# A change to a kernel

A Trainium2 kernel in Tile for eight cores. Each change is traced through the code before it is run; then its result is given, and at the end why.

## The inputs

From the reference program:

~~~python
D_MODEL = 1024
BATCH = 1
SEQ = 1024
DEPTH = 1
D_MIX = D_MODEL
D_HGRN = D_MIX // 2
D_CONV = D_MIX - D_HGRN
HGRN_HEAD_DIM = 128
HGRN_HEADS = D_HGRN // HGRN_HEAD_DIM
CHUNK = 64
CONV_WIDTH = 31
CONV_PAD = CONV_WIDTH // 2
N_IN = 5 * D_HGRN + 2 * D_CONV
PEER_HEADS = 8
PEER_KEYS = 128
PEER_EXPERTS = PEER_KEYS * PEER_KEYS
PEER_TOPK = 16
PEER_DKEY = 256
PEER_HALF = PEER_DKEY // 2
PEER_BLOCK = 128
EPS = 1e-6
kernel_name = 'hgrn2_conformer_peer_hybrid_encoder'
_drawn_inputs = setup_float32
def setup_float32(seed: int = 0) -> dict:
    key = jax.random.key(0)
    ks = jax.random.split(key, 24)
    nrm = jax.random.normal
    f32 = jnp.float32
    Dm = D_MODEL
    return {
        'x': nrm(ks[0], (BATCH, SEQ, Dm), f32),
        'c': nrm(ks[1], (BATCH, Dm), f32),
        'ada_w': nrm(ks[2], (DEPTH, Dm, 6 * Dm), f32) * (0.5 * Dm ** -0.5),
        'ada_b': nrm(ks[3], (DEPTH, 6 * Dm), f32) * 0.02,
        'norm_mix_g': 1.0 + 0.05 * nrm(ks[4], (DEPTH, Dm), f32),
        'w_in': nrm(ks[5], (DEPTH, Dm, N_IN), f32) * Dm ** -0.5,
        'lb_gamma_fwd': 0.1 * nrm(ks[6], (DEPTH + 1, D_HGRN), f32),
        'lb_gamma_bwd': 0.1 * nrm(ks[7], (DEPTH + 1, D_HGRN), f32),
        'hgrn_norm_g': 1.0 + 0.05 * nrm(ks[8], (DEPTH, D_HGRN), f32),
        'conv_w': nrm(ks[9], (DEPTH, CONV_WIDTH, D_CONV), f32) * CONV_WIDTH ** -0.5,
        'conv_b': 0.02 * nrm(ks[10], (DEPTH, D_CONV), f32),
        'conv_ln_g': 1.0 + 0.05 * nrm(ks[11], (DEPTH, D_CONV), f32),
        'conv_ln_b': 0.02 * nrm(ks[12], (DEPTH, D_CONV), f32),
        'w_out': nrm(ks[13], (DEPTH, D_MIX, Dm), f32) * D_MIX ** -0.5,
        'norm_ffn_g': 1.0 + 0.05 * nrm(ks[14], (DEPTH, Dm), f32),
        'peer_wq': nrm(ks[15], (DEPTH, Dm, PEER_HEADS * PEER_DKEY), f32) * Dm ** -0.5,
        'peer_keys1': nrm(ks[16], (DEPTH, PEER_KEYS, PEER_HALF), f32) * PEER_HALF ** -0.5,
        'peer_keys2': nrm(ks[17], (DEPTH, PEER_KEYS, PEER_HALF), f32) * PEER_HALF ** -0.5,
        'peer_u': nrm(ks[18], (DEPTH, PEER_EXPERTS, Dm), f32) * Dm ** -0.5,
        'peer_v': nrm(ks[19], (DEPTH, PEER_EXPERTS, Dm), f32),
        'final_ada_w': nrm(ks[20], (Dm, 2 * Dm), f32) * (0.5 * Dm ** -0.5),
        'final_ada_b': 0.02 * nrm(ks[21], (2 * Dm,), f32),
        'final_norm_g': 1.0 + 0.05 * nrm(ks[22], (Dm,), f32),
    }
def setup_float32(seed=0):
    import zlib
    import numpy as np
    out = dict(_drawn_inputs(seed))
    spreads = {}
    factors = {'norm_mix_g': 2.798,
     'lb_gamma_fwd': 8.0,
     'lb_gamma_bwd': 8.0,
     'hgrn_norm_g': 3.813,
     'conv_b': 16.163,
     'conv_ln_g': 11.946,
     'conv_ln_b': 29.683,
     'norm_ffn_g': 3.073}
    for name, (base, spread) in spreads.items():
        noise = np.random.default_rng([zlib.crc32(name.encode()), seed]).standard_normal(out[name].shape)
        drawn = base * np.exp(spread * noise) if base else spread * noise
        out[name] = __import__('jax').numpy.asarray(drawn.astype(out[name].dtype))
    for name, factor in factors.items():
        out[name] = (out[name] * factor).astype(out[name].dtype)
    return out
def setup_inputs():
    return {k: jnp.asarray(v).astype(jnp.bfloat16) for k, v in setup_float32(0).items()}
~~~

## The kernel

This version passes the check below. Parts that the changes do not touch are left out, as marked.

~~~python
import numpy as np
import concourse.bass as bass
import concourse.tile as tile
from concourse import mybir
from concourse.kernels.custom_comms.mesh import tile_mesh_einops_device
F32 = mybir.dt.float32
BF = mybir.dt.bfloat16
I32 = mybir.dt.int32
ALU = mybir.AluOpType
ACT = mybir.ActivationFunctionType
AX = mybir.AxisListType
ALL = ("core_a", "core_b", "hbm")
RG = [list(range(8))]
# ... lines 14 to 26 left out
def kernel(tc, ins, outs):
# ... lines 28 to 52 left out
    sel_d = nc.inline_tensor(sel_np, "sel_c")
    cm_d = nc.inline_tensor(cm_np, "cmask_c")
# ... lines 55 to 57 left out
    wq = ins["peer_wq"][0]
# ... lines 59 to 61 left out
    es = ExitStack()
    with es:
        persist = es.enter_context(tc.sbuf_pool(name="persist", bufs=1))
        psA = es.enter_context(tc.psum_pool(name="psA", bufs=1))
        psT = es.enter_context(tc.psum_pool(name="psT", bufs=2))
        def pa(name):
# ... lines 68 to 73 stand in the diff
        sel = persist.tile([128, 8, 128], BF, name="sel")
        ones = persist.tile([128, 128], BF, name="ones")
        nc.vector.memset(ones[:], 1.0)
        epsb = persist.tile([128, 1], F32, name="epsb")
# ... lines 78 to 81 left out
        h2h = persist.tile([128, 1024], BF, name="h2h")
        h2l = persist.tile([128, 1024], BF, name="h2l")
        g2bc = persist.tile([128, 1024], BF, name="g2bc")
        gfbc = persist.tile([128, 1024], BF, name="gfbc")
        fshbc = persist.tile([128, 1024], BF, name="fshbc")
# ... lines 87 to 92 stand in the diff
        def rsqrt(dst, src):
            n, w = src.shape
            nc.gpsimd.tensor_scalar(dst, src, EPS, None, ALU.add)
            nc.gpsimd.tensor_tensor(dst, dst, mhalf[0:n, 0:w], ALU.pow)
        def rsqrt_act(dst, src):
            n = src.shape[0]
            nc.scalar.activation(dst, src, ACT.Ln, bias=epsb[0:n])
            nc.scalar.activation(dst, dst, ACT.Exp, scale=-0.5)
# ... lines 101 to 104 left out
        veca = fp.tile([8, 128], BF, name="veca")
        vecb = fp.tile([12, 128], BF, name="vecb")
# ... lines 107 to 115 stand in the diff
            nc.sync.dma_start(out=adaw[:, a * 4:(a + 1) * 4, :],
                              in_=ada_w[a * 512:(a + 1) * 512, :].rearrange("(k p) c -> p k c", p=128))
        nc.sync.dma_start(out=fadaw[:], in_=fada_w.rearrange("(k p) c -> p k c", p=128))
        for a in range(4):
            nc.sync.dma_start(out=xs[:, 2 * a:2 * a + 2, :], in_=xv[:, 2 * a:2 * a + 2, :])
        wh = fp.tile([128, 3, 8, 128], BF, name="wh", tag="wh")
        for j, off in ((1, pid * 128 + 512), (0, head * 128), (2, head * 128 + 1536)):
            nc.sync.dma_start(out=wh[:, j, :, :], in_=w_in[:, bass.ds(off, 128)].rearrange("(k p) c -> p k c", p=128))
        xo = fp.tile([128, 1024], BF, name="xo")
        nc.sync.dma_start(out=xo[:], in_=x[bass.ds(pid * 128, 128), :])
        xh = fp.tile([32, 1024], BF, name="xh")
        nc.sync.dma_start(out=xh[0:16, :], in_=x[bass.ds((pid * 128 + 1008) % 1024, 16), :])
        nc.sync.dma_start(out=xh[16:32, :], in_=x[bass.ds((pid * 128 + 128) % 1024, 16), :])
        nc.gpsimd.affine_select(out=ident[:], in_=ones[:], pattern=[[-1, 128]], compare_op=ALU.is_equal, fill=0.0,
                                base=0, channel_multiplier=1)
# ... lines 131 to 135 left out
        nc.gpsimd.dma_start(out=cw[:], in_=ins["conv_w"][0].rearrange("w (k p) -> (w k) p", p=128))
        vload(nc.gpsimd, vecb, 0, ins["norm_mix_g"][0], 8)
# ... lines 138 to 145 stand in the diff
        nc.scalar.activation(csig[:], colc[:], ACT.Sigmoid)
        cact = fp.tile([128, 8], BF, name="cact")
# ... lines 148 to 150 left out
        ps = pa("mv")
        for j in range(6):
            for k in range(8):
                nc.tensor.matmul(ps[:, j:j + 1], lhsT=adaw[:, k, j * 128:(j + 1) * 128], rhs=cact[:, k:k + 1],
                                 start=(k == 0), stop=(k == 7))
        for j in range(2):
# ... lines 157 to 163 stand in the diff
        gath = persist.tile([128, 8, 8], F32, name="gath")
# ... lines 165 to 175 stand in the diff
        for i in range(8):
            nc.scalar.activation(junk[:], xs[:, i, :], ACT.Square, scale=1.0 / 32, accum_out=ssx[:, i:i + 1])
        def xscale(i):
            rsqrt(rsx[:, i:i + 1], ssx[:, i:i + 1])
            nc.vector.tensor_scalar(xs[:, i, :], xs[:, i, :], rsx[:, i:i + 1], None, ALU.mult)
        xscale(0)
        for i in range(8):
            if i < 7:
                xscale(i + 1)
            tp = pt("tpx")
            for k in range(8):
                nc.tensor.transpose(tp[:, k * 128:(k + 1) * 128], xs[:, i, k * 128:(k + 1) * 128], perm[:])
            eng = nc.scalar.copy if i >= 6 else nc.vector.tensor_copy
# ... lines 189 to 215 stand in the diff
        nc.vector.tensor_sub(lbd[:, 0:1], col[:, 8:9], col[:, 9:10])
        nc.vector.tensor_sub(lbd[:, 1:2], col[:, 10:11], col[:, 11:12])
        nc.vector.tensor_sub(lbd[:, 2:3], lbd[:, 1:2], lbd[:, 0:1])
        nc.vector.scalar_tensor_tensor(lbd[:, 3:4], lbd[:, 2:3], flags[:, 0:1], lbd[:, 0:1], ALU.mult, ALU.add)
# ... lines 220 to 232 left out
        wzq = fp.tile([128, 2, 8, 128], BF, name="wzq", tag="bb")
        wv = fp.tile([128, 8, 128], BF, name="wv", tag="e4")
        for k in range(8):
            if k % 2:
# ... lines 237 to 243 stand in the diff
        wc = wgc[:, :, 512:1536]
        un0 = persist.tile([128, 4, 1024], BF, name="un0", tag="ws")
        nc.sync.dma_start(out=un0[:], in_=ins["peer_u"][0][0:512, :].rearrange("(c p) d -> p c d", p=128))
        bz = fp.tile([128, 4], F32, name="bz")
        bv = fp.tile([128, 128], F32, name="bv")
        ps = pa("pb1")
# ... lines 250 to 261 left out
        vv = fp.tile([128, 8, 128], BF, name="vv", tag="r4")
        kf = fp.tile([128, 1024], BF, name="kf", tag="r5")
        logf = fp.tile([128, 1024], F32, name="logf", tag="h2")
        HS = [slice(0, 512), slice(512, 1024)]
        for hf in range(2):
# ... lines 267 to 272 left out
        for hf in range(2):
            nc.scalar.activation(logf[:, HS[hf]], sg[:, HS[hf]], ACT.Ln, scale=omlb[:], bias=lb[:])
        nc.scalar.preload_act_table_set("exp_and_others")
        bb = fp.tile([128, 1024], F32, name="bb", tag="bb2")
        for hf in range(2):
            ps = pa("pq")
            for k in range(8):
                nc.tensor.matmul(ps[:], lhsT=wzq[:, 0, k, :], rhs=xT[:, k, HS[hf]], start=(k == 0), stop=(k == 7))
            nc.scalar.activation(qz[:, HS[hf]], ps[:], ACT.Tanh, scale=0.5, bias=bz[:, 2:3])
            nc.vector.tensor_tensor_scan(bb[:, HS[hf]], smask[:], logf[:, HS[hf]], 0.0, ALU.mult, ALU.add)
            nc.vector.tensor_scalar(qz[:, HS[hf]], qz[:, HS[hf]], 0.5, 0.5, ALU.mult, ALU.add)
# ... lines 284 to 289 stand in the diff
                for k in range(8):
                    nc.tensor.matmul(ps[:, i * 128:(i + 1) * 128],
                                     lhsT=xT[:, k, (hf * 4 + i) * 128:(hf * 4 + i + 1) * 128],
# ... lines 293 to 305 stand in the diff
            for k in range(8):
                nc.tensor.transpose(tp[:, k * 128:(k + 1) * 128], xn[:, k * 128:(k + 1) * 128], ident[:])
            xn = fp2.tile([128, 1024], BF, name="xn")
            nc.vector.tensor_scalar(xn[0:32, :], xh[:], sso[0:32, 3:4], None, ALU.mult)
            th = pt("tph")
# ... lines 311 to 321 left out
        e1 = fp.tile([128, 1024], BF, name="e1")
        e2 = fp.tile([128, 1024], BF, name="e2")
        e3 = fp.tile([128, 1024], BF, name="e3")
# ... lines 325 to 327 left out
        qr, kr, qe, ku = e1, e2, e3, e4
        an = fp.tile([128, 16], F32, name="an")
# ... lines 330 to 345 stand in the diff
            nc.vector.tensor_tensor(bm[:, N, :], b3[:, N, :], b3[:, N, 31:32].broadcast_to([128, 8, 64]), ALU.subtract)
            nc.scalar.activation(e4[:, H], blf[:, H], ACT.Exp)
            nc.scalar.activation(an[:, N], b3[:, N, 63], ACT.Exp)
            nc.scalar.activation(e1[:, H], bmf[:, H], ACT.Exp)
            nc.scalar.activation(e2[:, H], bmf[:, H], ACT.Exp, scale=-1.0)
            nc.scalar.activation(e3[:, H], bb[:, H], ACT.Exp)
            nc.vector.tensor_mul(ku[:, H], kf[:, H], e4[:, H])
# ... lines 353 to 369 stand in the diff
            nc.gpsimd.tensor_copy(zz[:, 2, N, 32:64], qr3[:, N, 32:64])
# ... lines 371 to 392 stand in the diff
                nc.tensor.matmul(ps[:, i * 128:(i + 1) * 128], lhsT=kr1,
                                 rhs=qr[:, t * 128:(t + 1) * 128], start=True, stop=False)
                nc.tensor.matmul(ps[:, i * 128:(i + 1) * 128], lhsT=kr2, rhs=qr2, start=False, stop=True)
# ... lines 396 to 408 stand in the diff
                (nc.vector.tensor_copy if i % 2 else nc.scalar.copy)(
                    osend[:, bass.ds(dirn * (7 - 2 * t) + t, 1), :].rearrange("p a t -> p (a t)"), ps[:, i * 128:(i + 1) * 128])
        sgate = fp.tile([128, 4, 128], F32, name="sgate")
# ... lines 412 to 418 stand in the diff
                for k in range(8):
                    nc.tensor.matmul(ps[:, m * 128:(m + 1) * 128], lhsT=wg[:, k, m * 128:(m + 1) * 128],
                                     rhs=hoT[:, k, 16:144], start=(k == 0), stop=(k == 7))
            nc.scalar.activation(gs[:], ps[:].rearrange("p (m t) -> p m t", m=4), ACT.Tanh, scale=0.5)
            nc.vector.tensor_scalar(gs[:], gs[:], 0.5, 0.5, ALU.mult, ALU.add)
# ... lines 424 to 426 left out
        def conv_in(m):
            pz = pa("pca")
            for k in range(8):
                nc.tensor.matmul(pz[:, 160:320], lhsT=wc[:, k, 512 + m * 128:512 + (m + 1) * 128],
                                 rhs=hoT[:, k, :], start=(k == 0), stop=(k == 7))
            for k in range(8):
                nc.tensor.matmul(pz[:, 0:160], lhsT=wc[:, k, m * 128:(m + 1) * 128],
                                 rhs=hoT[:, k, :], start=(k == 0), stop=(k == 7))
            csg = fp2.tile([128, 160], F32, name="csg")
            nc.scalar.activation(csg[:], pz[:, 160:320], ACT.Tanh, scale=0.5)
            nc.vector.tensor_scalar(csg[:], csg[:], 0.5, 0.5, ALU.mult, ALU.add)
            nc.vector.tensor_tensor(hc[:, m, :], pz[:, 0:160], csg[:], ALU.mult)
            nc.vector.tensor_scalar(hc[:, m, 0:16], hc[:, m, 0:16], flags[:, 1:2], None, ALU.mult)
            nc.vector.tensor_scalar(hc[:, m, 144:160], hc[:, m, 144:160], flags[:, 2:3], None, ALU.mult)
        def conv(m):
            pc = pa("pcv")
            for w in range(31):
                nc.tensor.matmul(pc[:, 0:128], lhsT=dgs[m // 2][:, m % 2, w, :], rhs=hc[:, m, w + 1:w + 129],
# ... lines 445 to 518 stand in the diff
                for kk in range(4):
                    dg = fp2.tile([128, 128], BF, name="dg")
                    nc.vector.tensor_scalar(dg[:], ident[:], src[:, hf * 4 + kk:hf * 4 + kk + 1], None, ALU.mult)
                    nc.tensor.matmul(ps[:, kk * 128:(kk + 1) * 128], lhsT=ones[:], rhs=dg[:], start=True, stop=True)
                nc.scalar.copy(dst[:, hf * 512:(hf + 1) * 512], ps[:])
        g1bc = fp.tile([128, 1024], BF, name="g1bc", tag="e4")
        spread(g1bc, modC[:, 16:24])
# ... lines 526 to 549 stand in the diff
        nc.vector.tensor_scalar(hnb[:], h2[:], ss2[:, 3:4], None, ALU.mult)
        tp = pt("th2")
        for k in range(8):
            nc.tensor.transpose(tp[:, k * 128:(k + 1) * 128], hnb[:, k * 128:(k + 1) * 128], ident[:])
        for k in range(8):
            tk = tp[:, k * 128:(k + 1) * 128].rearrange("p (h t) -> p h t", h=2)
            if k % 2:
# ... lines 557 to 566 stand in the diff
            for j in range(4):
                m = m4 * 4 + j
                for k in range(8):
                    nc.tensor.matmul(ps[:, j * 128:(j + 1) * 128], lhsT=wqt[m // 8][:, k, (m % 8) * 128:(m % 8 + 1) * 128],
                                     rhs=hn2T[:, :, k, :], start=(k == 0), stop=(k == 7))
# ... lines 572 to 577 left out
                                 rhs=keysT[:, m % 2, :], start=True, stop=True)
# ... lines 579 to 584 stand in the diff
        spread(gfbc, gfc)
        spread(fshbc, modC[:, 48:56])
# ... lines 587 to 602 stand in the diff
            tmp = pp2.tile([128, 128], F32, name="tmp")
# ... lines 604 to 659 left out
        tp = pt("tsl")
        for j in range(3):
            nc.tensor.transpose(tp[:, j * 128:(j + 1) * 128], slots[:, j, :, :].rearrange("p h j -> p (h j)"), ident[:])
        slT = pp.tile([128, 3, 128], BF, name="slT")
        nc.vector.tensor_copy(slT[:], tp[:, 0:384].rearrange("p (j t) -> p j t", j=3))
# ... lines 665 to 670 stand in the diff
            if sub == 0:
                wsends.append((pp if ch % 2 == 0 else persist).tile([128, 8, 16, 32], BF, name="wsend", tag="ws"))
            wsend = wsends[ch]
            tt0 = ch * 32 + sub * 16
            def bc16(j):
                return slT[:, j, tt0:tt0 + 16].unsqueeze(1).broadcast_to([128, 128, 16])
            oa = pp2.tile([128, 128, 16], BF, name="oa")
            ob = pp2.tile([128, 128, 16], BF, name="ob")
# ... lines 679 to 681 left out
            for t4i in range(4):
                ps = pa("pw")
                for j in range(4):
                    t = t4i * 4 + j
                    nc.tensor.matmul(ps[:, j * 128:(j + 1) * 128], lhsT=ob[:, :, t], rhs=oa[:, :, t], start=True, stop=True)
                t0 = sub * 16 + t4i * 4
# ... lines 688 to 751 stand in the diff
~~~

## The check

Each version is built for the chip and then run in the instruction-level simulator with its race detector on. The run must end, and the outputs must be finite and agree with the reference within bounds. A version can fail by a data race, a semaphore race, a deadlock, NaN or inf, wrong values, a read of memory that it has not written, or a refusal by the build. The simulator fills memory that was never written with NaN and refuses most reads of bytes that still belong to an earlier tile. Tile gives a tile its slot at its first write; tiles of one tag take their slots in the order in which the code first writes them, while other ready work may be reordered; a deadlock over slots is found when the kernel is built. The race detector takes semaphore waits and drains, with what follows from them, as order. Queue order serves between TensorE's matmuls and transposes, except in the row-tile case below; on another engine it does not order a compute instruction's write after an earlier compute instruction's read, whatever the distance. It also counts as data races, when nothing orders them, two engines on one PSUM bank and 32-partition quadrant, reads included; two matmuls from different row tiles of one tiling mode into one bank and quadrant; and two Pool instructions in which different Q7 cores both read or both write the same 16 partitions, the cores being counted from each operand's start partition. A wait on an engine's compute instruction covers its earlier compute instructions. Most reads of SBUF or PSUM bytes last written under another tensor's name are refused, padding included.

## Change 1, to the kernel above

~~~diff
--- before.py
+++ after.py
@@ -68,6 +68,9 @@
             return psA.tile([128, 512], F32, tag="a", name=name, bufs=4)
         def pt(name):
             return psT.tile([128, 1024], BF, tag="t", name=name)
+        def pf2(name):
+            return psA.tile([128, 2048], BF, tag="f", name=name, bufs=1)
+        POOL, PE, DVE, SCA = (mybir.EngineType.Pool, mybir.EngineType.PE, mybir.EngineType.DVE, mybir.EngineType.Activation)
         ident = persist.tile([128, 128], BF, name="ident")
         flags = persist.tile([128, 4], F32, name="flags")
         cmask = persist.tile([128, 128], I32, name="cmask")
@@ -87,6 +90,7 @@
         hn2T = persist.tile([128, 2, 8, 64], BF, name="hn2T")
         iotai = persist.tile([128, 128], I32, name="iotai")
         keysT = persist.tile([128, 2, 128], BF, name="keysT")
+        pool_order = es.enter_context(tc.manual_schedule(engines={POOL}))
         front = ExitStack()
         fp = front.enter_context(tc.sbuf_pool(name="front", bufs=1))
         fp2 = front.enter_context(tc.sbuf_pool(name="front2", bufs=2))
@@ -107,9 +111,9 @@
         vec2 = fp.tile([32, 128], BF, name="vec2")
         def vload(eng, tl, row, ap, n):
             eng.dma_start(out=tl[row:row + n, :], in_=ap.rearrange("(k p) -> k p", p=128))
-        adaw = fp.tile([128, 8, 768], BF, name="adaw", tag="w16", bufs=3)
+        adaw = persist.tile([128, 8, 768], BF, name="adaw", tag="w16", bufs=3)
         fadaw = fp.tile([128, 8, 256], BF, name="fadaw", tag="h3")
-        xs = fp.tile([128, 8, 1024], BF, name="xs", tag="w16", bufs=3)
+        xs = persist.tile([128, 8, 1024], BF, name="xs", tag="w16", bufs=3)
         xv = x.rearrange("(i p) d -> p i d", p=128)
         vload(nc.sync, vecc, 0, ins["c"][0], 8)
         for a in range(2):
@@ -138,8 +142,17 @@
         nc.gpsimd.dma_start(out=vecb[8:10, :], in_=ins["lb_gamma_fwd"][:, bass.ds(head * 128, 128)])
         nc.gpsimd.dma_start(out=vecb[10:12, :], in_=ins["lb_gamma_bwd"][:, bass.ds(head * 128, 128)])
         nc.gpsimd.dma_start(out=flags[:], in_=flags_d[bass.ds(pid, 1), :, :].rearrange("a p f -> (a p) f"))
+        for row, ap, n in ((0, ins["norm_ffn_g"][0], 8), (8, ins["final_norm_g"], 8), (16, ins["hgrn_norm_g"][0], 4),
+                           (20, ins["conv_b"][0], 4), (24, ins["conv_ln_g"][0], 4), (28, ins["conv_ln_b"][0], 4)):
+            vload(nc.gpsimd, vec2, row, ap, n)
+        nc.gpsimd.dma_start(out=cmask[:], in_=cm_d[:, :])
+        keys = fp.tile([128, 2, 128], BF, name="keys")
+        nc.gpsimd.dma_start(out=keys[:, 0, :], in_=ins["peer_keys1"][0])
+        nc.gpsimd.dma_start(out=keys[:, 1, :], in_=ins["peer_keys2"][0])
+        nc.gpsimd.iota(iotai[:], [[1, 128]], base=0, channel_multiplier=0)
+        nc.gpsimd.dma_start(out=sel[:], in_=sel_d[:, :, :])
         colc = fp.tile([128, 8], F32, name="colc")
-        tp = pt("tpv")
+        tp = pf2("tpv")
         nc.tensor.transpose(tp[:, 0:8], vecc[:], ident[0:8, 0:8])
         nc.vector.tensor_copy(colc[:], tp[:, 0:8])
         csig = fp.tile([128, 8], F32, name="csig")
@@ -157,7 +170,7 @@
             for k in range(8):
                 nc.tensor.matmul(ps[:, 6 + j:7 + j], lhsT=fadaw[:, k, j * 128:(j + 1) * 128], rhs=cact[:, k:k + 1],
                                  start=(k == 0), stop=(k == 7))
-        tp = pt("tpa")
+        tp = pf2("tpa")
         nc.tensor.transpose(tp[:, 0:8], veca[:], ident[0:8, 0:8])
         nc.vector.tensor_copy(cola[:], tp[:, 0:8])
         nc.vector.tensor_add(pay[:], ps[:, 0:8], cola[:])
@@ -165,11 +178,11 @@
         tile_mesh_einops_device(tc, gath[:], pay[:], repeat="R p c -> S p R c", replica_groups=RG)
         modC = persist.tile([128, 64], F32, name="modC")
         cwT = fp.tile([128, 124], BF, name="cwT")
-        tp = pt("tpc")
+        tp = pf2("tpc")
         nc.tensor.transpose(tp[:, 0:124], cw[:], ident[0:124, 0:124])
         nc.vector.tensor_copy(cwT[:], tp[:, 0:124])
         cwv = cwT[:].rearrange("p (w m) -> p m w", m=4)
-        xT = fp.tile([128, 8, 1024], BF, name="xT", tag="w16", bufs=3)
+        xT = persist.tile([128, 8, 1024], BF, name="xT", tag="w16", bufs=3)
         junk = fp.tile([128, 1024], BF, name="junk")
         ssx = fp.tile([128, 8], F32, name="ssx")
         rsx = fp.tile([128, 8], F32, name="rsx")
@@ -189,27 +202,23 @@
             eng(xT[:, :, bass.ds((dirn * (7 - 2 * i) + i) * 128, 128)], tp[:].rearrange("p (k t) -> p k t", k=8))
         dgs = []
         for j in range(2):
-            dg = fp.tile([128, 2, 31, 128], BF, name=f"dgm{j}", tag="w16", bufs=3)
+            dg = persist.tile([128, 2, 31, 128], BF, name=f"dgm{j}", tag="w16", bufs=3)
             dgs.append(dg)
         def build_dg(m):
             nc.gpsimd.affine_select(out=dgs[m // 2][:, m % 2, :, :],
                                     in_=cwv[:, m, :].unsqueeze(2).broadcast_to([128, 31, 128]),
                                     pattern=[[0, 31], [-1, 128]], compare_op=ALU.is_equal, fill=0.0, base=0,
                                     channel_multiplier=1)
+        sso = fp.tile([128, 4], F32, name="sso")
+        nc.vector.memset(sso[:], 1.0)
+        nc.scalar.activation(junk[:], xo[:], ACT.Square, scale=1.0 / 32, accum_out=sso[:, 0:1])
+        nc.scalar.activation(junk[0:32, :], xh[:], ACT.Square, scale=1.0 / 32, accum_out=sso[0:32, 1:2])
+        hoT = fp.tile([128, 8, 160], BF, name="hoT")
+        rsqrt(sso[:, 2:4], sso[:, 0:2])
         build_dg(0)
-        for row, ap, n in ((0, ins["norm_ffn_g"][0], 8), (8, ins["final_norm_g"], 8), (16, ins["hgrn_norm_g"][0], 4),
-                           (20, ins["conv_b"][0], 4), (24, ins["conv_ln_g"][0], 4), (28, ins["conv_ln_b"][0], 4)):
-            vload(nc.gpsimd, vec2, row, ap, n)
-        nc.gpsimd.dma_start(out=cmask[:], in_=cm_d[:, :])
-        keys = fp.tile([128, 2, 128], BF, name="keys")
-        nc.gpsimd.dma_start(out=keys[:, 0, :], in_=ins["peer_keys1"][0])
-        nc.gpsimd.dma_start(out=keys[:, 1, :], in_=ins["peer_keys2"][0])
-        nc.gpsimd.iota(iotai[:], [[1, 128]], base=0, channel_multiplier=0)
-        nc.gpsimd.dma_start(out=sel[:], in_=sel_d[:, :, :])
-        for m in range(1, 4):
-            build_dg(m)
+        build_dg(1)
         col = fp.tile([128, 12], F32, name="col")
-        tp = pt("tpv")
+        tp = pf2("tpv")
         nc.tensor.transpose(tp[:, 0:12], vecb[:], ident[0:12, 0:12])
         nc.vector.tensor_copy(col[:], tp[:, 0:12])
         lbd = fp.tile([128, 4], F32, name="lbd")
@@ -237,7 +246,7 @@
                 nc.scalar.activation(wzq[:, :, k, :], wh[:, 0:2, k, :], ACT.Copy, scale=A1[:, k:k + 1])
             else:
                 nc.vector.tensor_scalar(wzq[:, :, k, :], wh[:, 0:2, k, :], A1[:, k:k + 1], None, ALU.mult)
-        wgc = fp.tile([128, 8, 1536], BF, name="wgc", tag="wgc")
+        wgc = persist.tile([128, 8, 1536], BF, name="wgc", tag="wgc")
         nc.vector.tensor_copy(wgc[0:1, 0, 0:1], A1[0:1, 0:1])
         nc.sync.dma_start(out=wgc[:], in_=w_in[:, 2048:3584].rearrange("(k p) c -> p k c", p=128))
         wg = wgc[:, :, 0:512]
@@ -284,6 +293,14 @@
             nc.vector.scalar_tensor_tensor(qf[:, HS[hf]], ps[:], bz[:, 0:1], qz[:, HS[hf]], ALU.add, ALU.mult)
         for k in range(8):
             nc.vector.tensor_scalar(wv[:, k, :], wh[:, 2, k, :], A1[:, k:k + 1], None, ALU.mult)
+        zz = fp.tile([128, 3, 16, 64], BF, name="zz", tag="wh")
+        nc.gpsimd.memset(zz[:], 0.0)
+        sT = fp.tile([128, 8, 128], BF, name="sT", tag="r1")
+        nc.gpsimd.memset(sT[:], 0.0)
+        build_dg(2)
+        build_dg(3)
+        abc = fp.tile([128, 128, 8], F32, name="abc", tag="bb")
+        nc.gpsimd.memset(abc[:, :, 0], 0.0)
         for hf in range(2):
             ps = pa("pv")
             for i in range(4):
@@ -293,13 +310,7 @@
                                      rhs=wv[:, k, :], start=(k == 0), stop=(k == 7))
             nc.vector.tensor_tensor(vv[:, hf * 4:(hf + 1) * 4, :], ps[:].rearrange("p (i t) -> p i t", i=4),
                                     bv[:].unsqueeze(1).broadcast_to([128, 4, 128]), ALU.add)
-        sso = fp.tile([128, 4], F32, name="sso")
-        nc.vector.memset(sso[:], 1.0)
-        nc.scalar.activation(junk[:], xo[:], ACT.Square, scale=1.0 / 32, accum_out=sso[:, 0:1])
-        nc.scalar.activation(junk[0:32, :], xh[:], ACT.Square, scale=1.0 / 32, accum_out=sso[0:32, 1:2])
-        hoT = fp.tile([128, 8, 160], BF, name="hoT")
         def own_tokens():
-            rsqrt(sso[:, 2:4], sso[:, 0:2])
             xn = fp2.tile([128, 1024], BF, name="xn")
             nc.vector.tensor_scalar(xn[:], xo[:], sso[:, 2:3], None, ALU.mult)
             tp = pt("tpo")
@@ -330,16 +341,11 @@
         kf3 = kf[:].rearrange("p (n c) -> p n c", c=64)
         e23 = e2[:].rearrange("p (n c) -> p n c", c=64)
         qr3 = qr[:].rearrange("p (n c) -> p n c", c=64)
-        zz = fp.tile([128, 3, 16, 64], BF, name="zz", tag="wh")
-        nc.gpsimd.memset(zz[:], 0.0)
-        sT = fp.tile([128, 8, 128], BF, name="sT", tag="r1")
-        nc.gpsimd.memset(sT[:], 0.0)
-        kuT = fp.tile([128, 8, 128], BF, name="kuT", tag="r3")
-        S0 = fp.tile([128, 128], F32, name="S0")
-        Sb = fp.tile([128, 16, 128], BF, name="Sb", tag="bb")
-        nc.gpsimd.memset(S0[:], 0.0)
-        nc.gpsimd.memset(Sb[:, 0, :], 0.0)
-        pus = []
+        kuT = fp.tile([128, 16, 128], BF, name="kuT")
+        nc.gpsimd.memset(kuT[:], 0.0)
+        Sb0 = fp.tile([128, 1024], BF, name="Sb0", tag="r3")
+        Sb1 = fp.tile([128, 1024], BF, name="Sb1", tag="h3")
+        SbS = [s_[:].rearrange("p (d n) -> p d n", n=8) for s_ in (Sb0, Sb1)]
         for hf in range(2):
             H, N = HS[hf], slice(hf * 8, hf * 8 + 8)
             nc.vector.tensor_tensor(bl[:, N, :], b3[:, N, 63:64].broadcast_to([128, 8, 64]), b3[:, N, :], ALU.subtract)
@@ -353,17 +359,21 @@
             tp = pt("tku")
             for i in range(4):
                 nc.tensor.transpose(tp[:, i * 128:(i + 1) * 128], ku[:, hf * 512 + i * 128:hf * 512 + (i + 1) * 128], ident[:])
-            nc.scalar.copy(kuT[:, hf * 4:hf * 4 + 4, :], tp[:, 0:512].rearrange("p (i t) -> p i t", i=4))
-            pu = [pa("pu0"), pa("pu1")]
             for par in range(2):
-                for j in range(4):
-                    n = hf * 8 + 2 * j + par
-                    if n == 15:
-                        continue
-                    p0 = 64 * par
-                    nc.tensor.matmul(pu[par][:, j * 128:(j + 1) * 128], lhsT=kuT[p0:p0 + 64, n // 2, :],
-                                     rhs=vv[p0:p0 + 64, n // 2, :], start=True, stop=True)
-            pus.append(pu)
+                P = slice(64 * par, 64 * par + 64)
+                nc.scalar.copy(kuT[P, hf * 8 + par:hf * 8 + 8:2, :], tp[P, 0:512].rearrange("p (i t) -> p i t", i=4))
+            pu = psA.tile([128, 128, 8], F32, name="pu", tag="f", bufs=1)
+            for j in range(8):
+                n = hf * 8 + j
+                for b in range(2):
+                    V = slice(64 * b, 64 * b + 64)
+                    nc.tensor.matmul(pu[:, V, j], lhsT=kuT[:, n, :], rhs=vv[:, n // 2, V], start=True, stop=True)
+            uv = pu[:].rearrange("p d n -> p (d n)")
+            nc.gpsimd.tensor_copy(abc[:, :, 1:8], an[:, hf * 8 + 1:hf * 8 + 8].unsqueeze(1).broadcast_to([128, 128, 7]))
+            if hf == 1:
+                nc.vector.scalar_tensor_tensor(pu[:, :, 0], Sb0[:].rearrange("p (d n) -> p d n", n=8)[:, :, 7], an[:, 8:9],
+                                               pu[:, :, 0], ALU.mult, ALU.add)
+            nc.vector.tensor_tensor_scan((Sb0, Sb1)[hf][:], abc[:].rearrange("p d n -> p (d n)"), uv, 0.0, ALU.mult, ALU.add)
             nc.vector.tensor_mul(qr[:, H], qf[:, H], e1[:, H])
             nc.vector.tensor_mul(zz[:, 0, N, 0:32], kf3[:, N, 0:32], e23[:, N, 0:32])
             nc.vector.tensor_mul(zz[:, 1, N, 32:64], kf3[:, N, 32:64], e23[:, N, 32:64])
@@ -371,22 +381,11 @@
             nc.vector.tensor_mul(qe[:, H], qf[:, H], e3[:, H])
         own_tokens()
         col2 = fp.tile([128, 32], F32, name="col2")
-        tp = pt("tpc")
+        tp = pf2("tpc")
         nc.tensor.transpose(tp[:, 0:32], vec2[:], ident[0:32, 0:32])
         nc.vector.tensor_copy(col2[:], tp[:, 0:32])
-        def states(hf, Sp):
-            for m in range(8):
-                n = hf * 8 + m
-                if n == 15:
-                    continue
-                Sn = fp2.tile([128, 128], F32, name="Sn", bufs=3)
-                nc.vector.scalar_tensor_tensor(Sn[:], Sp[:], an[:, n:n + 1],
-                                               pus[hf][m % 2][:, (m // 2) * 128:(m // 2 + 1) * 128], ALU.mult, ALU.add)
-                nc.gpsimd.tensor_copy(Sb[:, n + 1, :], Sn[:])
-                Sp = Sn
-            return Sp
         def scores(hf):
-            ps = psA.tile([128, 512], F32, tag="f", name="psc", bufs=2)
+            ps = pa("psc")
             for i in range(4):
                 t = hf * 4 + i
                 kr1, kr2, qr2 = [zz[:, j, 2 * t:2 * t + 2, :].rearrange("p n c -> p (n c)") for j in range(3)]
@@ -396,13 +395,13 @@
             nc.vector.copy_predicated(sT[:, hf * 4:(hf + 1) * 4, :], cmask[:].unsqueeze(1).broadcast_to([128, 4, 128]), ps[:].rearrange("p (i t) -> p i t", i=4))
         osend = fp.tile([128, 8, 128], BF, name="osend", tag="r5")
         def outputs(hf):
-            ps = psA.tile([128, 512], F32, tag="f", name="po", bufs=2)
+            ps = pa("po")
             for i in range(4):
                 t = hf * 4 + i
                 nc.tensor.matmul(ps[:, i * 128:(i + 1) * 128], lhsT=vv[:, t, :], rhs=sT[:, t, :], start=True, stop=False)
-                for j in range(2):
+                for j in range(0 if t else 1, 2):
                     n = 2 * t + j
-                    nc.tensor.matmul(ps[:, i * 128 + j * 64:i * 128 + (j + 1) * 64], lhsT=Sb[:, n, :],
+                    nc.tensor.matmul(ps[:, i * 128 + j * 64:i * 128 + (j + 1) * 64], lhsT=SbS[(n - 1) // 8][:, :, (n - 1) % 8],
                                      rhs=qe[:, n * 64:(n + 1) * 64], start=False, stop=(j == 1))
             for i in range(4):
                 t = hf * 4 + i
@@ -412,7 +411,7 @@
         gs = fp.tile([128, 4, 128], F32, name="gs", tag="c1")
         hc = fp.tile([128, 4, 160], BF, name="hc")
         cy = fp.tile([128, 4, 128], F32, name="cy", tag="c2")
-        cyb = fp.tile([128, 4, 128], BF, name="cyb")
+        cyb = fp.tile([128, 4, 128], BF, name="cyb", tag="e3")
         def gate():
             ps = pa("pg")
             for m in range(4):
@@ -445,74 +444,23 @@
                                  start=(w == 0), stop=(w == 30))
             nc.scalar.activation(cy[:, m, :], pc[:, 0:128], ACT.Identity, bias=col2[:, 20 + m:21 + m])
             nc.vector.tensor_copy(cyb[:, m, :], cy[:, m, :])
-        Sp = states(0, S0)
         scores(0)
         scores(1)
-        Sp = states(1, Sp)
         gate()
         conv_in(0)
         outputs(0)
         outputs(1)
         orecv = fp.tile([128, 8, 128], BF, name="orecv", tag="r2")
         tile_mesh_einops_device(tc, orecv[:], osend[:], rearrange="R p S t -> S p R t", replica_groups=RG)
-        wo = fp.tile([128, 8, 1024], BF, name="wo", tag="w16", bufs=3)
-        nc.vector.tensor_copy(wo[0:1, 0, 0:1], osend[0:1, 0, 0:1])
+        wo = persist.tile([128, 8, 1024], BF, name="wo", tag="w16", bufs=3)
         nc.sync.dma_start(out=wo[:], in_=w_out.rearrange("(k p) c -> p k c", p=128))
-        for m in range(1, 4):
-            conv_in(m)
-        un1 = fp.tile([128, 12, 1024], BF, name="un1", tag="wgc")
-        nc.sync.dma_start(out=un1[:], in_=ins["peer_u"][0][512:2048, :].rearrange("(c p) d -> p c d", p=128))
-        for m in range(4):
-            conv(m)
-        wqt = []
-        for j in range(2):
-            wqh = fp.tile([128, 8, 1024], BF, name=f"wq{j}", tag="w16", bufs=3)
-            nc.sync.dma_start(out=wqh[:], in_=wq[:, j * 1024:(j + 1) * 1024].rearrange("(k p) c -> p k c", p=128))
-            wqt.append(wqh)
-        def u_transpose(c):
+        def u_transpose(c, act):
             un = un0[:, c, :] if c < 4 else un1[:, c - 4, :]
             tp = pt("tu")
             for k in range(8):
                 nc.tensor.transpose(tp[:, k * 128:(k + 1) * 128], un[:, k * 128:(k + 1) * 128], ident[:])
-            eng = nc.scalar.copy if c % 2 else nc.vector.tensor_copy
+            eng = nc.scalar.copy if act else nc.vector.tensor_copy
             eng(uT[:, :, c * 128:(c + 1) * 128], tp[:].rearrange("p (k t) -> p k t", k=8))
-        of = fp.tile([128, 4, 128], F32, name="of", tag="c1")
-        for m in range(4):
-            nc.vector.tensor_add(of[:, m, :], orecv[:, m, :], orecv[:, 4 + m, ::-1])
-        osq = fp.tile([128, 4, 128], BF, name="osq", tag="r1")
-        nc.scalar.activation(osq[:], of[:], ACT.Square, scale=128.0 ** -0.5)
-        pon = psA.tile([128, 512], F32, tag="f", name="pon", bufs=2)
-        nc.tensor.matmul(pon[:], lhsT=ones[:], rhs=osq[:].rearrange("p m t -> p (m t)"), start=True, stop=True)
-        nc.scalar.preload_act_table_set("natural_log_exp_and_others")
-        ol = fp.tile([128, 512], F32, name="ol", tag="h2")
-        rsqrt_act(ol[:], pon[:])
-        nc.vector.tensor_mul(of[:], of[:], sgate[:])
-        oT = fp.tile([128, 8, 128], BF, name="oT", tag="e1")
-        nc.vector.tensor_mul(oT[:, 0:4, :], of[:], ol[:].rearrange("p (m t) -> p m t", m=4))
-        pm = pa("pmu")
-        for m in range(4):
-            nc.tensor.matmul(pm[:, 0:128], lhsT=ones[:], rhs=cyb[:, m, :], start=(m == 0), stop=(m == 3))
-        u_transpose(0)
-        u_transpose(1)
-        cmu = fp.tile([128, 128], F32, name="cmu")
-        nc.scalar.mul(cmu[:], pm[:, 0:128], 1.0 / 512)
-        cd = fp.tile([128, 4, 128], F32, name="cd", tag="r3")
-        nc.vector.tensor_tensor(cd[:], cy[:], cmu[:].unsqueeze(1).broadcast_to([128, 4, 128]), ALU.subtract)
-        csq = fp.tile([128, 4, 128], BF, name="csq")
-        nc.scalar.activation(csq[:], cd[:], ACT.Square, scale=512.0 ** -0.5)
-        pm = pa("pvar")
-        for m in range(4):
-            nc.tensor.matmul(pm[:, 0:128], lhsT=ones[:], rhs=csq[:, m, :], start=(m == 0), stop=(m == 3))
-        crs = fp.tile([128, 128], F32, name="crs")
-        rsqrt_act(crs[:], pm[:, 0:128])
-        nc.scalar.preload_act_table_set("exp_and_others")
-        nc.vector.tensor_tensor(cd[:], cd[:], crs[:].unsqueeze(1).broadcast_to([128, 4, 128]), ALU.mult)
-        for m in range(4):
-            nc.vector.tensor_scalar(cd[:, m, :], cd[:, m, :], col2[:, 24 + m:25 + m], col2[:, 28 + m:29 + m], ALU.mult, ALU.add)
-        cs = fp.tile([128, 4, 128], F32, name="cs", tag="e2")
-        nc.scalar.activation(cs[:], cd[:], ACT.Tanh, scale=0.5)
-        nc.vector.tensor_scalar(cs[:], cs[:], 0.5, 0.5, ALU.mult, ALU.add)
-        nc.vector.tensor_tensor(oT[:, 4:8, :], cd[:], cs[:], ALU.mult)
         def spread(dst, src):
             for hf in range(2):
                 ps = pa("pbc")
@@ -526,24 +474,79 @@
         A2 = fp.tile([128, 8], F32, name="A2")
         nc.vector.scalar_tensor_tensor(A2[:], modC[:, 32:40], 1.0, col2[:, 0:8], ALU.add, ALU.mult)
         for j in range(2):
-            tp = pt("tpk")
+            tp = pf2("tpk")
             nc.tensor.transpose(tp[:, 0:128], keys[:, j, :], ident[:])
             nc.vector.tensor_copy(keysT[:, j, :], tp[:, 0:128])
-        u_transpose(2)
-        u_transpose(3)
-        h2 = fp.tile([128, 1024], F32, name="h2", tag="h3")
+        for c in range(1, 4):
+            u_transpose(c, c % 2)
+        comb = tc.manual_schedule(engines={PE, DVE, SCA})
+        comb.__enter__()
+        for m in range(1, 4):
+            conv_in(m)
+        for m in range(4):
+            conv(m)
+        of = fp.tile([128, 4, 128], F32, name="of", tag="c1")
+        for m in range(4):
+            nc.vector.tensor_add(of[:, m, :], orecv[:, m, :], orecv[:, 4 + m, ::-1])
+        un1 = persist.tile([128, 12, 1024], BF, name="un1", tag="wgc")
+        for b in range(2):
+            nc.vector.tensor_copy(un1[0:1, 6 * b, 0:1], of[0:1, 3, 0:1])
+            nc.sync.dma_start(out=un1[:, 6 * b:6 * b + 6, :],
+                              in_=ins["peer_u"][0][512 + 768 * b:1280 + 768 * b, :].rearrange("(c p) d -> p c d", p=128))
+        wqt = []
+        for j in range(2):
+            wqh = persist.tile([128, 8, 1024], BF, name=f"wq{j}", tag="w16", bufs=3)
+            nc.sync.dma_start(out=wqh[:], in_=wq[:, j * 1024:(j + 1) * 1024].rearrange("(k p) c -> p k c", p=128))
+            wqt.append(wqh)
+        osq = fp.tile([128, 4, 128], BF, name="osq", tag="r1")
+        nc.scalar.activation(osq[:], of[:], ACT.Square, scale=128.0 ** -0.5)
+        pm = pa("pmu")
+        for m in range(4):
+            nc.tensor.matmul(pm[:, 0:128], lhsT=ones[:], rhs=cyb[:, m, :], start=(m == 0), stop=(m == 3))
+        pon = pa("pon")
+        nc.tensor.matmul(pon[:], lhsT=ones[:], rhs=osq[:].rearrange("p m t -> p (m t)"), start=True, stop=True)
+        cmu = fp.tile([128, 128], F32, name="cmu")
+        nc.scalar.mul(cmu[:], pm[:, 0:128], 1.0 / 512)
+        cd = fp.tile([128, 4, 128], F32, name="cd", tag="r3")
+        nc.vector.tensor_tensor(cd[:], cy[:], cmu[:].unsqueeze(1).broadcast_to([128, 4, 128]), ALU.subtract)
+        csq = fp.tile([128, 4, 128], BF, name="csq", tag="r5")
+        nc.scalar.activation(csq[:], cd[:], ACT.Square, scale=512.0 ** -0.5)
+        nc.scalar.preload_act_table_set("natural_log_exp_and_others")
+        ol = fp.tile([128, 512], F32, name="ol", tag="h2")
+        rsqrt_act(ol[:], pon[:])
+        nc.vector.tensor_mul(of[:], of[:], sgate[:])
+        pv2 = pa("pvar")
+        for m in range(4):
+            nc.tensor.matmul(pv2[:, 0:128], lhsT=ones[:], rhs=csq[:, m, :], start=(m == 0), stop=(m == 3))
+        crs = fp.tile([128, 128], F32, name="crs")
+        rsqrt_act(crs[:], pv2[:, 0:128])
+        nc.scalar.preload_act_table_set("exp_and_others")
+        u_transpose(0, 1)
+        oT = fp.tile([128, 8, 128], BF, name="oT", tag="e1")
+        nc.vector.tensor_mul(oT[:, 0:4, :], of[:], ol[:].rearrange("p (m t) -> p m t", m=4))
+        nc.vector.tensor_tensor(cd[:], cd[:], crs[:].unsqueeze(1).broadcast_to([128, 4, 128]), ALU.mult)
+        for m in range(4):
+            nc.vector.tensor_scalar(cd[:, m, :], cd[:, m, :], col2[:, 24 + m:25 + m], col2[:, 28 + m:29 + m], ALU.mult, ALU.add)
+        cs = fp.tile([128, 4, 128], F32, name="cs", tag="e2")
+        nc.scalar.activation(cs[:], cd[:], ACT.Tanh, scale=0.5)
+        nc.vector.tensor_scalar(cs[:], cs[:], 0.5, 0.5, ALU.mult, ALU.add)
+        nc.vector.tensor_mul(oT[:, 4:8, :], cd[:], cs[:])
+        h2 = fp.tile([128, 1024], F32, name="h2", tag="h1")
         pmix = [pa("pmix0"), pa("pmix1")]
         for n, ks in enumerate(([0, 1, 2, 3], [4, 5, 6, 7])):
             for hf in range(2):
                 for k in ks:
                     nc.tensor.matmul(pmix[hf][:], lhsT=oT[:, k, :], rhs=wo[:, k, HS[hf]], start=(k == 0), stop=(k == 7))
+            if n == 0:
+                u_transpose(4, 0)
+                u_transpose(5, 1)
         ss2 = fp.tile([128, 4], F32, name="ss2")
         for hf in range(2):
             nc.vector.tensor_mul(h2[:, HS[hf]], pmix[hf][:], g1bc[:, HS[hf]])
             nc.vector.tensor_add(h2[:, HS[hf]], h2[:, HS[hf]], xo[:, HS[hf]])
             nc.scalar.activation(junk[:, HS[hf]], h2[:, HS[hf]], ACT.Square, scale=1.0 / 32, accum_out=ss2[:, hf:hf + 1])
-        for c in range(4, 8):
-            u_transpose(c)
+        u_transpose(6, 0)
+        u_transpose(7, 1)
         nc.vector.tensor_add(ss2[:, 2:3], ss2[:, 0:1], ss2[:, 1:2])
         rsqrt(ss2[:, 3:4], ss2[:, 2:3])
         hnb = fp2.tile([128, 1024], BF, name="hnb", tag="xn")
@@ -557,10 +560,14 @@
                 nc.scalar.activation(hn2T[:, :, k, :], tk, ACT.Identity, scale=A2[:, k:k + 1], bias=modC[:, 24 + k:25 + k])
             else:
                 nc.vector.tensor_scalar(hn2T[:, :, k, :], tk, A2[:, k:k + 1], modC[:, 24 + k:25 + k], ALU.mult, ALU.add)
-        for c in range(8, 16):
-            u_transpose(c)
+        comb.__exit__(None, None, None)
+        hall = persist.tile([128, 2, 8, 8, 64], BF, name="hall", tag="w16", bufs=3)
+        for hf in range(2):
+            tile_mesh_einops_device(tc, hall[:, hf], hn2T[:, hf, :, :], repeat="R p k t -> S p R k t", replica_groups=RG)
         nc.gpsimd.tensor_copy(h2h[:], h2[:])
         nc.gpsimd.tensor_sub(h2l[:], h2[:], h2h[:])
+        for c in range(8, 10):
+            u_transpose(c, c % 2)
         skey = persist.tile([128, 16, 128], F32, name="skey", tag="ws")
         for m4 in range(4):
             ps = pa("pqy")
@@ -579,6 +586,12 @@
             nc.vector.scalar_tensor_tensor(
                 skey[:, m4 * 4:(m4 + 1) * 4, :].bitcast(I32), ps2[:].rearrange("p (j n) -> p j n", j=4).bitcast(I32),
                 -128, iotai[:].unsqueeze(1).broadcast_to([128, 4, 128]), ALU.bitwise_and, ALU.bitwise_or)
+        vts = []
+        for a in range(2):
+            vt = persist.tile([128, 8, 1024], BF, name=f"vt{a}", tag="w16", bufs=3)
+            nc.gpsimd.tensor_copy(vt[0:1, 0, 0:1], hall[0:1, 1, 0, 0, 0:1])
+            nc.sync.dma_start(out=vt[:], in_=ins["peer_v"][0][a * 1024:(a + 1) * 1024, :].rearrange("(c p) d -> p c d", p=128))
+            vts.append(vt)
         gfc = fp.tile([128, 8], F32, name="gfc")
         nc.vector.scalar_tensor_tensor(gfc[:], modC[:, 56:64], 1.0, col2[:, 8:16], ALU.add, ALU.mult)
         spread(g2bc, modC[:, 40:48])
@@ -587,16 +600,6 @@
         front.close()
         pp = es.enter_context(tc.sbuf_pool(name="peer", bufs=1, reuse_waits="tile"))
         pp2 = es.enter_context(tc.sbuf_pool(name="peer2", bufs=2, reuse_waits="tile"))
-        halls = []
-        for hf in range(2):
-            hall = pp.tile([128, 8, 8, 64], BF, name=f"hall{hf}")
-            tile_mesh_einops_device(tc, hall[:], hn2T[:, hf, :, :], repeat="R p k t -> S p R k t", replica_groups=RG)
-            halls.append(hall)
-        vt = pp.tile([128, 16, 1024], BF, name="vt")
-        nc.vector.tensor_copy(vt[0:1, 0, 0:1], halls[1][0:1, 0, 0, 0:1])
-        for c4 in range(4):
-            nc.sync.dma_start(out=vt[:, c4 * 4:(c4 + 1) * 4, :],
-                              in_=ins["peer_v"][0][c4 * 512:(c4 + 1) * 512, :].rearrange("(c p) d -> p c d", p=128))
         Ag = pp.tile([128, 16, 8, 8, 16], BF, name="Ag")
         tops = pp.tile([128, 16, 16], F32, name="tops")
         for m in range(16):
@@ -665,6 +668,7 @@
         irep = pp.tile([128, 128, 16], BF, name="irep")
         nc.gpsimd.iota(irep[:], [[1, 128], [0, 16]], base=0, channel_multiplier=0, allow_small_or_imprecise_dtypes=True)
         wrs = []
+        wrall = persist.tile([128, 3, 8, 16, 32], BF, name="wrall", tag="wgc")
         wsends = []
         def w_build(step):
             ch, sub = divmod(step, 2)
@@ -688,64 +692,84 @@
                 nc.scalar.copy(wsend[:, :, :, t0:t0 + 4].rearrange("p S c t -> p (S c) t"),
                                ps[:].rearrange("p (t e) -> p e t", t=4))
             if sub == 1:
-                wr = pp.tile([128, 8, 16, 32], BF, name=f"wr{ch}", tag="wr", bufs=3)
-                tile_mesh_einops_device(tc, wr[:], wsend[:], rearrange="R p S c t -> S p R c t", replica_groups=RG)
+                wr = wrall[:, ch] if ch < 3 else pp.tile([128, 8, 16, 32], BF, name="wr3", tag="ws")[:]
+                tile_mesh_einops_device(tc, wr, wsend[:], rearrange="R p S c t -> S p R c t", replica_groups=RG)
                 wrs.append(wr)
         for hf in range(2):
             for c in range(16):
+                if hf == 0 and c < 6:
+                    u_transpose(c + 10, c % 2)
                 ps = pa("pact")
                 for k in range(8):
                     nc.tensor.matmul(ps[:], lhsT=uT[:, k, c * 128:(c + 1) * 128],
-                                     rhs=halls[hf][:, :, k, :], start=(k == 0), stop=(k == 7))
+                                     rhs=hall[:, hf, :, k, :], start=(k == 0), stop=(k == 7))
                 nc.scalar.activation(Ag[:, c, hf * 4:(hf + 1) * 4, :, :],
                                      ps[:].rearrange("p (R q t) -> p q R t", R=8, q=4), ACT.Gelu)
                 if hf == 1 and c % 2 == 1:
                     w_build(c // 2)
         groups = [(0, 4), (4, 7), (7, 8)]
         ss3 = pp.tile([128, 4], F32, name="ss3")
-        def pf(g, j):
+        gelu_done = nc.scalar.preload_act_table_set("natural_log_exp_and_others")
+        ym = tc.manual_schedule(engines={PE})
+        ym.__enter__()
+        outv = out[0].rearrange("(r p) d -> p r d", p=128)
+        pfins = {}
+        def group_start(g):
+            rows = slice(groups[g][0] * 16, groups[g][1] * 16)
+            np_ = rows.stop - rows.start
             if g % 2:
-                return psT.tile([128, 512], F32, tag="t", name=f"pfin{j}")
-            return psA.tile([128, 512], F32, tag="f", name=f"pfin{j}", bufs=2)
-        for g, (q0, q1) in enumerate(groups):
-            np_ = (q1 - q0) * 16
-            rows = slice(q0 * 16, q1 * 16)
-            pfin = [pf(g, j) for j in range(2)]
+                pfin = [psT.tile([128, 512], F32, tag="t", name=f"pfin{j}") for j in range(2)]
+            else:
+                pfb = psA.tile([128, 2, 512], F32, tag="f", name="pfin", bufs=1)
+                pfin = [pfb[:, 0, :], pfb[:, 1, :]]
+            pfins[g] = pfin
             for hf in range(2):
-                sl = slice(hf * 512, (hf + 1) * 512)
-                nc.tensor.matmul(pfin[hf][0:np_, :], lhsT=ident[:, rows], rhs=h2h[:, sl], start=True, stop=False)
-                nc.tensor.matmul(pfin[hf][0:np_, :], lhsT=ident[:, rows], rhs=h2l[:, sl], start=False, stop=False)
-            for q in range(q0, q1):
-                wr = wrs[q // 2]
-                t0 = (q % 2) * 16
-                wv = wr[:].rearrange("p R c t -> p c R t")[:, :, :, t0:t0 + 16]
-                nc.vector.tensor_tensor(Ag[:, :, q, :, :], Ag[:, :, q, :, :], wv, ALU.mult)
-                ysend = pp2.tile([128, 1024], BF, name="ysend", tag="oa")
-                for hf in range(2):
-                    sl = slice(hf * 512, (hf + 1) * 512)
-                    ps = pa("py")
-                    for c in range(16):
-                        nc.tensor.matmul(ps[:], lhsT=Ag[:, c, q, :, :].rearrange("p R t -> p (R t)"),
-                                         rhs=vt[:, c, sl], start=(c == 0), stop=(c == 15))
-                    nc.vector.tensor_mul(ysend[:, sl], ps[:], g2bc[:, sl])
-                yrecv = pp2.tile([128, 1024], BF, name="yrecv", tag="ob")
-                tile_mesh_einops_device(tc, yrecv[:], ysend[:], rearrange="R (S a) d -> S (R a) d", replica_groups=RG)
-                for hf in range(2):
-                    nc.tensor.matmul(pfin[hf][0:np_, :], lhsT=sel[:, q, rows], rhs=yrecv[:, hf * 512:(hf + 1) * 512],
-                                     start=False, stop=(q == q1 - 1))
+                nc.tensor.matmul(pfin[hf][0:np_, :], lhsT=ident[:, rows], rhs=h2h[:, HS[hf]], start=True, stop=False)
+                nc.tensor.matmul(pfin[hf][0:np_, :], lhsT=ident[:, rows], rhs=h2l[:, HS[hf]], start=False, stop=False)
+        def expert_sum(q):
+            wr = wrs[q // 2]
+            t0 = (q % 2) * 16
+            wv = wr.rearrange("p R c t -> p c R t")[:, :, :, t0:t0 + 16]
+            nc.vector.tensor_tensor(Ag[:, :, q, :, :], Ag[:, :, q, :, :], wv, ALU.mult)
+            ysend = pp2.tile([128, 1024], BF, name="ysend", tag="oa")
+            for hf in range(2):
+                ps = pa("py")
+                for c in range(16):
+                    nc.tensor.matmul(ps[:], lhsT=Ag[:, c, q, :, :].rearrange("p R t -> p (R t)"),
+                                     rhs=vts[c // 8][:, c % 8, HS[hf]], start=(c == 0), stop=(c == 15))
+                nc.vector.tensor_mul(ysend[:, HS[hf]], ps[:], g2bc[:, HS[hf]])
+            yrecv = pp2.tile([128, 1024], BF, name="yrecv", tag="ob")
+            tile_mesh_einops_device(tc, yrecv[:], ysend[:], rearrange="R (S a) d -> S (R a) d", replica_groups=RG)
+            return yrecv
+        def reduce(q, yrecv):
+            g = [i for i, (a, b) in enumerate(groups) if a <= q < b][0]
+            rows = slice(groups[g][0] * 16, groups[g][1] * 16)
+            np_ = rows.stop - rows.start
+            if q == groups[g][0]:
+                group_start(g)
+            pfin = pfins[g]
+            for hf in range(2):
+                nc.tensor.matmul(pfin[hf][0:np_, :], lhsT=sel[:, q, rows], rhs=yrecv[:, HS[hf]],
+                                 start=False, stop=(q == groups[g][1] - 1))
+            if q < groups[g][1] - 1:
+                return
             zj = pp.tile([128, 1024], BF, name="zj", tag="irep")
             zo = pp2.tile([128, 1024], BF, name="zo")
             for hf in range(2):
-                sl = slice(hf * 512, (hf + 1) * 512)
-                nc.scalar.activation(zj[0:np_, sl], pfin[hf][0:np_, :], ACT.Square, scale=1.0 / 32, accum_out=ss3[0:np_, hf:hf + 1])
+                nc.scalar.activation(zj[0:np_, HS[hf]], pfin[hf][0:np_, :], ACT.Square, scale=1.0 / 32, accum_out=ss3[0:np_, hf:hf + 1])
             nc.vector.tensor_add(ss3[0:np_, 2:3], ss3[0:np_, 0:1], ss3[0:np_, 1:2])
-            rsqrt(ss3[0:np_, 3:4], ss3[0:np_, 2:3])
-            outv = out[0].rearrange("(r p) d -> p r d", p=128)
+            rsqrt_act(ss3[0:np_, 3:4], ss3[0:np_, 2:3])
             for hf in range(2):
-                sl = slice(hf * 512, (hf + 1) * 512)
                 z1 = pp2.tile([128, 512], F32, name="z1", tag="tz")
-                nc.vector.scalar_tensor_tensor(z1[0:np_, :], pfin[hf][0:np_, :], ss3[0:np_, 3:4], gfbc[0:np_, sl], ALU.mult, ALU.mult)
-                nc.vector.tensor_add(zo[0:np_, sl], z1[0:np_, :], fshbc[0:np_, sl])
-                oall = pp.tile([128, 8, 512], BF, name="oall", tag=f"hall{hf}")
-                tile_mesh_einops_device(tc, oall[0:np_], zo[0:np_, sl], repeat="R p d -> S p R d", replica_groups=RG)
-                (nc.sync, nc.scalar)[hf].dma_start(out=outv[rows, :, sl], in_=oall[0:np_])
+                nc.vector.scalar_tensor_tensor(z1[0:np_, :], pfin[hf][0:np_, :], ss3[0:np_, 3:4], gfbc[0:np_, HS[hf]], ALU.mult, ALU.mult)
+                nc.vector.tensor_add(zo[0:np_, HS[hf]], z1[0:np_, :], fshbc[0:np_, HS[hf]])
+            oall = persist.tile([128, 8, 1024], BF, name="oall", tag="w16", bufs=3)
+            tile_mesh_einops_device(tc, oall[0:np_], zo[0:np_, :], repeat="R p d -> S p R d", replica_groups=RG)
+            (nc.sync, nc.scalar)[g % 2].dma_start(out=outv[rows, :, :], in_=oall[0:np_])
+        yr = expert_sum(0)
+        for q in range(1, 8):
+            yn = expert_sum(q)
+            reduce(q - 1, yr)
+            yr = yn
+        reduce(7, yr)
+        ym.__exit__(None, None, None)
~~~

### Trace

1. The diff in order.
- `pf2`: PSUM tag "f", one buffer of [128,2048] BF.
- Pool put under `manual_schedule`.
- `adaw`, `xs`, `xT`, `dgm*`, `wgc`, `wo`, `un1`, `wq*` moved from `fp` to `persist` (tags "w16", "wgc").
- Vector, cmask, keys and sel loads moved earlier.
- `sso` and its `rsqrt` moved ahead of `build_dg(0)`.
- `zz` and `sT` moved ahead of the `pv` loop; `build_dg(2)` and `build_dg(3)` moved down to stand behind them, before `abc`, which is new.
- The state recurrence becomes `pu` plus a scan into `Sb0`/`Sb1`; `kuT` grows to 16 chunks.
- `psc` and `po` go to tag "a".
- The conv/norm part is reordered under `comb`.
- `hall` and two `vt` tiles use "w16"; `wrall` uses "wgc"; `wr3` uses pp "ws".
- The tail is pipelined as `expert_sum`/`reduce`, with `oall` in "w16".

2. PSUM space. Tag "a" has 4 banks. Tag "f" holds 2048·2 = 4096 bytes, so 2 banks; `pu` is 128·8·4 = 4096 bytes and `pfb` is 2·512·4 = 4096. `psT` has two tiles of 2048 bytes. The sum is 8 banks, which fits.

3. Does a `pu` matmul cross a bank? `pu[:, V, j]` with V = 0:64 covers bytes up to 63·32 + 7·4 + 4 = 2048, and V = 64:128 starts at 2048. Each stays in one bank. Every matmul has `start=True`. The Trainium skill's PSUM page says `first_mm` clears bits over the bank, not data, and nothing accumulates here, so the eight interleaved columns survive.

4. State values. For hf=0, n=3: i=1, par=1, so `kuT[64:128, 3, :]` holds ku for the second half of token tile 1 and rows 0:64 are zero from the Pool memset. Contraction with `vv[:, 1, V]` gives that chunk's update only. The stepped slice `hf*8+par:hf*8+8:2` names 4 chunks, matching `i=4`. The memset precedes the scalar copies as a tracked write-after-write.

5. The scan. At n=0 of each d, `abc` is 0, so the previous d's state is dropped; at n=1..7 it is `an[hf*8+n]`. For hf=1, column 0 gains `Sb0[..,7]·an[8]`, which is the carry. Output chunk n uses `SbS[(n-1)//8][:, :, (n-1)%8]`: n=1 gives Sb0 slot 0, n=8 gives Sb0 slot 7, n=15 gives Sb1 slot 6. n=0 is skipped by `range(0 if t else 1, 2)`, where the old S0 was zero. The carry is rounded to bf16 once, a small error. The scan and the STT each take one PSUM tensor input, as VectorE permits. Reading two banks in one instruction is stated as legal on the advanced-details page of the Trainium skill.

6. Does `po` at t=0 lose accumulation? The first matmul has `start=True` over 128 columns, then j=1 adds on 64:128. The next i's start clears only bits after t=0 is complete. Values stay.

7. Tags changed in `fp`. `abc` on "bb" follows `wzq`, both 4096 bytes, and the last `pq` matmul precedes its memset. `zz` on "wh" follows the `wv` scaling, the last read of `wh`. `Sb1` on "h3" follows `fadaw`, read by `mv`, and then `qz`, last read for `qf`. `cyb` on "e3" follows `qe`, last read by `outputs(1)`, before `conv`. `csq` on "r5" follows `osend`, whose collective precedes `of`. `cd` on "r3" follows `Sb0`. `sT` is the first tile on "r1"; the earlier holders of "h1" lie in left-out lines, and `h2` comes very late.

8. "w16" with 3 slots, in first-write order: adaw, xs, xT, dgm0, dgm1, wo, wq0, wq1, hall, vt0, vt1, oall×3. dgm0 waits for the `mv` matmuls; dgm1, now written after `qf`, waits for the `xs` transposes; wo waits for the `xT` readers; wq0/wq1 wait for `conv`; hall waits for `pmix`; vt0/vt1 wait for `pqy`. Each releasing reader precedes its claimant in code. Could `oall` block? Group 0 takes hall's slot after the last `pact`. Group 1's `oall` comes in `reduce(6)`, after `expert_sum(7)`, the last reader of vt. No cycle.

9. Pool in fixed order. `rsqrt(sso)` waits on ACT squares of `xo`/`xh`, whose loads and predecessors come earlier. The `abc` copy waits on `an`, written above it; for hf=1 it also waits for the hf=0 scan. The `vt` touch waits for the `hall` collective, issued earlier, and for the `wq` readers, also earlier. Operands start at partition 0, so no two cores swap partitions.

10. `comb` order. DVE touches `un1` after `conv_in(3)` and `gate`, the last `wgc` readers, which stand earlier on PE. PE's `pon` needs `osq`, then `of`, then `orecv`, all earlier. PE reaches `u_transpose(4)` after the `un1` DMA is issued. `pmu`, `pon`, `pvar`, `pmix0`, `pmix1` each find an "a" slot whose readers come earlier. `u_transpose(1..3)` reads `un0` only, so the late binding of `un1` is harmless.

11. uT coverage: 1–3, 0, 4–7, 8–9, then c+10 for c=0..5 gives 10..15. Chunk 10 is made at c=0 and read at c=10. `wrall` (3·8192 = 24576 bytes, equal to `wgc` and `un1`) is first written in `w_build(1)`, during hf=1, after all `un1` reads. `skey` on persist "ws" follows the `un0` transposes.

12. `wr3` on pp "ws" follows wsend0 and wsend2. It is claimed by the ch=3 collective, while wsend3 sits in persist. `wr` is now an access pattern on both branches, so `wr.rearrange` is well formed.

13. Tail. `yrecv` 2 needs `yrecv` 0 released; `reduce(0)` stands between `expert_sum(1)` and `expert_sum(2)`. pfin g=1 uses two "t" tiles, and g=2 reuses "f" after g=0's `z1` reads. Row counts 64, 48 and 16 match `rows`. `rsqrt_act` uses `epsb[0:n]`, which is written at the start.

14. SBUF. `persist` gains 49152 + 24576 = 73728 bytes; the peer phase drops hall 16384, vt 32768 and wr 24576, also 73728. In `fp` and `fp2`, kuT adds 4096 while cyb 1024, csq 1024, S0 512 and Sn 1536 go, 4096 together. The known terms balance; only "h1" is unseen.

15. Collectives landing in reused slots depend on their ready signals following the slot release. The code gives them tiles in ordinary tags, so Tile holds the dependency.

16. Weighing: no step reached a failure. The riskiest access is the `pu`/scan pair in the single "f" buffer, closed by bank-level tracking and by `abc[:, :, 0]` being zero. Residual doubt lies in builder checks on the bf16 scan output and in scheduling under nested manual orders. The forecast is a pass.

Verdict before the run: it passes the check (chance of passing: 71 in 100).

### Result

The version passed the check.

## Why change 1 passed

A near version read memory that it had not written, or went out of bounds:

~~~text
concourse.bass_interp.WorkerFailure: Worker process crashed during simulation: 1 (exit code 1), 2 (exit code 1), 3 (exit code 1), 4 (exit code 1), 5 (exit code 1), 6 (exit code 1), 7 (exit code 1), 8 (exit code 1)
Worker 1 raised RuntimeError: Attempt to read data for sbuf tensor dgm1_396 (id: 49) accessed memory that's potentially conflicting with
- xs_146 (line 116, id: 29)
(The other workers' errors are in this exception's `raised`, and on stderr.)
~~~

From that version to this one:

~~~diff
--- before.py
+++ after.py
@@ -299,4 +299,5 @@
         nc.gpsimd.memset(sT[:], 0.0)
         build_dg(2)
+        build_dg(3)
         abc = fp.tile([128, 128, 8], F32, name="abc", tag="bb")
         nc.gpsimd.memset(abc[:, :, 0], 0.0)
~~~

The risk is the second half of `dgm1`. The passing kernel filled it with `for m in range(1, 4): build_dg(m)`. The change removes that loop and writes the calls separately: `build_dg(1)` after `build_dg(0)`, then `build_dg(2)` and `build_dg(3)` after the `sT` memset.

`build_dg` writes `dgs[m // 2][:, m % 2, :, :]`, so m = 2 and 3 are the two halves of `dgm1`. `conv(m)` reads `dgs[m // 2][:, m % 2, w, :]` for m = 0 to 3 and 31 taps, so all four halves must be written. `build_dg(3)` is the only writer of `dgm1[:, 1]`.

In the near version, which lacks only that line, `build_dg(2)` still claims the slot for `dgm1`. With `bufs=3` on "w16" and first writes in the order adaw, xs, xT, dgm0, dgm1, that slot was `xs`'s. The unwritten half therefore still holds `xs`, and the message names exactly `dgm1_396` against `xs_146`. The refused read is likely a `conv(3)` matmul; the message does not name the instruction.

The rule that decides is the check's: a slot goes to a tile at its first write, and most reads of bytes that still belong to an earlier tile are refused. Here every half has a writer that stands before `conv`.

The trace in hindsight. The forecast was right. The real risk was closed only in part: step 1 lists `build_dg(2)` and `build_dg(3)` as moved, and step 8 puts `dgm1` after `xs` in "w16", which is the pair the message names. No step counted the four calls against the four halves that `conv` reads, as step 11 did for `uT`. Step 16 named the `pu`/scan pair as riskiest instead.

Step 7 left the "h1" lines unseen, and step 14 left "h1" out of its sum. Step 15 rested on a general statement about Tile. The pass settles space, the nested manual schedules and the bf16 scan output for build and simulator; chip behaviour is not run.

To carry over. When a loop that fills parts of a tile is split into separate calls, count the calls against every part that is read later. One write claims the whole slot, and the parts left unwritten still hold the earlier tile's bytes.
